# A change to a kernel

A Trainium2 kernel in raw Bass. Each change is traced through the code before it is run; then its result is given, and at the end why.

## The inputs

From the reference program:

~~~python
D_MODEL = 2048
BATCH = 1
SEQ = 128
DEPTH = 1
DEC_BATCH = 1
DEC_SEQ = 512
PAST_LEN = 128
GRID_W = 64
N_MOD = 6
EPS = 1e-6
GLA_HEADS = 4
GLA_DK = D_MODEL // 16
GLA_DV = D_MODEL // 8
GLA_KW = GLA_HEADS * GLA_DK
GLA_VW = GLA_HEADS * GLA_DV
GLA_RANK = 16
GLA_TAU = 16.0
GLA_CHUNK = 64
SWA_HEADS = 16
SWA_KV_HEADS = 4
SWA_GROUP = SWA_HEADS // SWA_KV_HEADS
SWA_HEAD_DIM = 64
SWA_QW = SWA_HEADS * SWA_HEAD_DIM
SWA_KVW = SWA_KV_HEADS * SWA_HEAD_DIM
WINDOW = 128
SWA_BLOCK = 128
ROPE_BASE = 10000.0
N_EXPERTS = 16
EXPERT_FF = D_MODEL // 2
CAPACITY_FACTOR = 2
IN_WIDTHS = (GLA_KW, GLA_KW, GLA_VW, GLA_VW, GLA_RANK, GLA_RANK, SWA_QW, SWA_KVW, SWA_KVW, D_MODEL, D_MODEL)
IN_DIM = 2 * GLA_KW + 2 * GLA_VW + 2 * GLA_RANK + SWA_QW + 2 * SWA_KVW + 2 * D_MODEL
kernel_name = 'hybrid_gla_swa_ec_diffusion_step'
~~~

The reference program's inputs, by name, type and shape:

~~~text
x_prompt: float32 [1, 128, 2048]
x_sample: float32 [1, 512, 2048]
state_gla_fwd: float32 [1, 1, 4, 128, 256]
state_gla_bwd: float32 [1, 1, 4, 128, 256]
cache_k: float32 [1, 1, 128, 4, 64]
cache_v: float32 [1, 1, 128, 4, 64]
c: float32 [1, 2048]
c_ctx: float32 [2048]
w_mod: float32 [1, 2048, 12288]
b_mod: float32 [1, 12288]
g_norm1: float32 [1, 2048]
w_in: float32 [1, 2048, 8736]
w_dec_f: float32 [1, 16, 512]
b_dec_f: float32 [1, 512]
w_dec_b: float32 [1, 16, 512]
b_dec_b: float32 [1, 512]
g_gla: float32 [1, 1024]
attn_sink: float32 [1, 16]
w_branch_a: float32 [1, 1024, 2048]
w_branch_b: float32 [1, 1024, 2048]
w_out: float32 [1, 2048, 2048]
g_norm2: float32 [1, 2048]
w_router: float32 [1, 2048, 16]
w_exp_gate: float32 [1, 16, 2048, 1024]
w_exp_up: float32 [1, 16, 2048, 1024]
w_exp_down: float32 [1, 16, 1024, 2048]
g_final: float32 [2048]
~~~

## The kernel

This version passes the check below. Parts that the changes do not touch are left out, as marked.

~~~python
from contextlib import ExitStack
import numpy as np
import concourse.bass as bass
from concourse import mybir
F32 = mybir.dt.float32
F32R = mybir.dt.float32r
I32 = mybir.dt.int32
U32 = mybir.dt.uint32
ALU = mybir.AluOpType
ACT = mybir.ActivationFunctionType
AX = mybir.AxisListType
ds = bass.ds
P = 128
D = 2048
KT = D // P
LAT, CTX = 512, 128
# ... lines 17 to 19 left out
BANK = 512
GH, GK, GV, RANK = 4, 128, 256, 16
# ... lines 22 to 27 left out
NE, FF = 16, 1024
# ... lines 29 to 31 left out
CAP = CAP_L + CAP_C
COL_GV = 2 * GH * GK
COL_GR = COL_GV + GH * GV
COL_GA = COL_GR + GH * GV
COL_SQ = COL_GA + 2 * RANK
COL_SKV = COL_SQ + SH * HD
COL_GATE_A = COL_SKV + 2 * SKV * HD
COL_GATE_B = COL_GATE_A + D
GA_TILES = 3
SLOTS = 4
SLOT = 2048
# ... lines 43 to 61 left out
EXP_G = 3 * 8
X1_BANKS = (5, 6, 7, 2, 3, 4)
XW = D + 16
PLACE = (0, 3, 1, 4, 2)
ROWS = 3 * 16
ESLOTS = 8
# ... lines 68 to 71 left out
SP = 4
# ... lines 73 to 75 left out
P_OUT = P_GATE + 4 * 48
MOD_ROWS = [[r for r in range(48) if 3 + 24 * (r // 24) + r % 24 * 21 // 24 == k] for k in range(48)]
GATE_PIECES = ((0, KT), (KT, 8), (KT + 8, KT), (2 * KT + 8, 8))
P_EXP = P_OUT + 4 * KT
P_END = P_EXP + NE * EXP_G
# ... lines 81 to 91 left out
    c[:, C_RST:C_RST + TOK] = (np.arange(TOK) % CH != 0)[None, :]
    before = np.where(i[None, :] >= i[:, None], 0.0, -1e30)
    after = np.where(i[None, :] <= i[:, None], 0.0, -1e30)
    c[:, C_SW:C_SW + P] = before
    c[:, C_SW + 2 * P:C_SW + 3 * P] = after
    c[:, C_SW3:C_SW3 + P] = before
    npair = HD // 4
    inv = (np.float32(10000.0) ** (-np.arange(npair, dtype=np.float32) / np.float32(npair))).astype(np.float32)
    tok = np.arange(LAT)
    d = i % HD
    pos = np.where((d < HD // 2)[:, None], (tok // 64)[None, :], (tok % 64)[None, :]).astype(np.float32)
    ang = pos * inv[d % npair][:, None]
    c[:, C_COS:C_COS + LAT] = np.cos(ang)
    c[:, C_SIN:C_SIN + LAT] = np.where((i % (2 * npair) < npair)[:, None], -np.sin(ang), np.sin(ang))
    c[0:CAP_L, C_FLIP:C_FLIP + CAP_L] = np.eye(CAP_L)[::-1]
    c[:, C_FROM] = i // 16 * 256
    return c
U_PLACE = [(5, 0, 3, 0), (6, 0, 4, 0), (5, 1, 3, 0), (6, 1, 4, 0), (5, 0, 7, 3), (6, 0, 8, 4), (5, 1, 7, 3),
           (6, 1, 8, 4), (5, 0, 9, 7)]
TILE_AT = ({4: 0, 0: 1, 1: 2, 2: 3, 3: 4}, {4: 0, 3: 1, 2: 2, 1: 3, 0: 4})
class Chain:
    def __init__(self, eng, sem):
        self.eng, self.sem, self.base, self.n = eng, sem, 0, 0
    def step(self, ins):
        ins.then_inc(self.sem, 1)
        self.n += 1
        self.eng.wait_ge(self.sem, self.base + self.n)
    def enter(self, i, per):
        self.start = self.n
        self.base = i * per
        self.per = per
    def leave(self, count):
        assert self.n - self.start == self.per, (self.n - self.start, self.per)
        self.n = self.start + count * self.per
        self.base = 0
def build(nc, T):
    w_mod = T["w_mod"][0].rearrange("(k p) n -> p k n", p=P)
    w_in = T["w_in"][0].rearrange("(k p) n -> p k n", p=P)
# ... lines 130 to 138 stand in the diff
    y_of = [T["y_sample"][0][t * P:(t + 1) * P, :] for t in range(4)] + [T["y_prompt"][0]]
    mod_dram = nc.dram_tensor("mod_rows", [2, 6 * D], F32, kind="Internal").ap()
    h2_dram = nc.dram_tensor("x1_scaled_rows", [TOK, XW], F32, kind="Internal").ap()
    mT_dram = nc.dram_tensor("merged_T", [P, KT, TOK], F32, kind="Internal").ap()
    y_dram = nc.dram_tensor("y_rows", [TOK, D], F32, kind="Internal").ap()
    def row_bcast(row, n=P):
        return row.partition_broadcast(n)
    with ExitStack() as ctx:
        def sb(name, shape, dt=F32):
            return ctx.enter_context(nc.sbuf_tensor(name, shape, dt))
        def sem(name):
            return ctx.enter_context(nc.semaphore(name))
        ps = ctx.enter_context(nc.psum_tensor("ps", [P, 8, BANK], F32))
        cst = sb("cst", [P, C_END])
        ring = sb("ring", [P, SLOTS, SLOT])
        hT = sb("hT", [P, KT, TOK])
        ar_at = nc.sbuf_base
        ar = sb("ar", [P, 30288])
        modc = sb("modc", [P, BANK])
        cond32 = sb("cond32", [P, KT, 32])
        stat = sb("stat", [P, 2 * NT])
        decay = sb("decay", [P, 4, NCH])
        rs_gla = sb("rs_gla", [P, NT * GH])
        sink = sb("sink", [P, SH])
        soft = sb("soft", [P, 2, 5, GRP])
        aff = sb("aff", [P, 1, NT + 1, 16])
        idxT = sb("idxT", [P, NE + 2], U32)
        gateT = sb("gateT", [P, NE])
        epsb = sb("epsb", [P, 1])
        gidx = sb("gidx", [CAP, 1], U32)
        sidx = sb("sidx", [CAP, 1], U32)
        part = decay
        ident = cst[:, C_ID:C_ID + P]
        def area(at, *dims):
            n = int(np.prod(dims))
            v = ar[:, at:at + n]
            if len(dims) == 2:
# ... lines 176 to 181 left out
        def hT_area(at, n):
            return hT[:, :, :].rearrange("p k t -> p (k t)")[:, at:at + n]
        modrow = area(6 * D, 2, BANK)
        junk = area(8 * D, D)
        xrow = area(9 * D, NT, D)
        cond = area(14 * D, P)
        first_w = area(2560, 4, SLOT)
# ... lines 189 to 228 left out
        x1 = area(0, NT, D)
        gt1 = area(13312, 2, D)
        wtmp = area(27216, NT, BANK)
        xa3 = area(10240, NT, BANK)
        A2c = [hT_area(12 * TOK + 2 * BANK * i, 2 * BANK).rearrange("p (a b) -> p a b", a=2) for i in range(2)]
        arows = cst[:, P:P + D]
# ... lines 235 to 238 left out
        gt2 = area(28240, D)
# ... lines 240 to 253 left out
        xs = area(0, XW)
        xsT = split_area("split_xsT", XW, 2, KT, CAP)
        hidT = split_area("split_hidT", XW + 2560, 2, FT, CAP)
        hid = area(XW + 3840, FF)
        ye = area(XW + 4864, D)
        spE = split_area("split_experts", XW + 6912, SP, 2, SLOT)
        exp_slot = [ring[:, 0, :], ring[:, 1, :]] + [hT_area(i * SLOT, SLOT) for i in range(5)] + [area(XW + 6912 + SP * 2 * SLOT, SLOT)]
        gfin = ring[:, 2, :]
        yrow = [area(0, D), arows, exp_slot[0], exp_slot[1], exp_slot[2]]
        y_part = ring[0:CAP, 3, :]
        last_rows, last_prompt = area(XW, D), area(XW + 6912, D)
# ... lines 265 to 268 left out
        exp_ready = [sem(f"expert_slot_ready{s}") for s in range(ESLOTS)]
        piece_high, piece_ready, piece_used = sem("pieces_high"), sem("pieces_ready"), sem("pieces_used")
# ... lines 271 to 321 left out
        def gate_split(sp, n, q, lo, hi):
            first = GATE_PIECES[q][0]
            def mod_sums(k):
                dve = sp.eng
                for r in MOD_ROWS[first + k]:
                    m, kk = r // 4, r % 4
                    part, row, g = m // 4, r % KT, G_GATE + mod_place(m)
                    v = ring[:, g % SLOTS, kk * BANK:(kk + 1) * BANK]
# ... lines 330 to 343 left out
            sp.pieces(P_GATE + first, n * 48, lambda k: G_GATE + gate_place((first + k) // 4), n * 6,
                      (hT, oT, hT, swT)[q], lo, hi, mod_sums)
        def gate1_rows(dve, i, k):
            for at, place in enumerate(GATE1_AT):
# ... lines 348 to 351 left out
                v = ring[:, g % SLOTS, row % 4 * BANK:(row % 4 + 1) * BANK]
# ... lines 353 to 364 left out
        def out_pieces(sp, eng, n, lo, hi):
            if lo == 0:
                eng.wait_ge(mT_ld, 16 * 3)
            sp.pieces(P_OUT, n * KT, G_OUT, n, hT, lo, min(hi, 12))
            sp.pieces(P_OUT, n * KT, G_OUT, n, mT_last, max(lo, 12), hi)
        units = [(t, g) for pair in (0, 2) for t in range(NT) for g in (pair, pair + 1)]
        def unit_keys(t):
            if t == NT - 1:
                return [(LAT, P)], [NT - 1]
            lo, hi = max(t - 1, 0), min(t + 1, LAT // P - 1)
            return [(lo * P, (hi - lo + 1) * P), (TOK, P)], [*range(lo, hi + 1), NT]
# ... lines 376 to 405 left out
        class Split:
            def __init__(self, eng, high):
                self.eng, self.high = eng, high
            def pieces(self, first, turn, granule, gturn, src, lo, hi, beside=None):
                for k in range(lo, hi):
                    s, g = (first + k) % SP, granule(k) if callable(granule) else granule + k // 4
                    raw = ring[:, g % SLOTS, :].rearrange("p (k n) -> p k n", k=4)[:, k % 4, :]
                    if self.high:
# ... lines 414 to 417 left out
                        self.eng.activation(spX[:, s, 0, :], (src[k] if type(src) is dict else src[:, k, :]), ACT.Copy).then_inc(piece_high, 1)
                    else:
# ... lines 420 to 423 left out
                        self.eng.tensor_tensor(spX[:, s, 1, :], (src[k] if type(src) is dict else src[:, k, :]), spX[:, s, 0, :].bitcast(F32),
                                               ALU.subtract).then_inc(piece_ready, 1)
# ... lines 426 to 437 left out
            def first_tokens(self, k):
# ... lines 439 to 441 left out
                else:
                    self.eng.wait_ge(piece_high, P_A + k + 1)
                    self.eng.tensor_tensor(spX[:, s, 1, :], hT[:, k, :], spX[:, s, 0, :].bitcast(F32), ALU.subtract)\
                        .then_inc(piece_ready, 1)
            def chunk(self, i, lo=0, hi=KT):
                self.pieces(P_A + KT * i, 0, lambda k: chunk_granule(i, k // 4), 0, hT, lo, hi, lambda k: gate1_rows(self.eng, i, k))
        block = ctx.enter_context(nc.Block())
        @block.sync
        def _(sync):
            def load(g, src, dst=None):
# ... lines 452 to 454 left out
                sync.sem_inc(loads_issued, 1)
                out = ring[:, s, :] if dst is None else dst(ring[:, s, :])
                sync.dma_start(out, src).then_inc(slot_ready[s], 16)
            def k4(v):
                return v.rearrange("p (k n) -> p k n", k=4)
            def k2(v):
                return v.rearrange("p (k n) -> p k n", k=2)
            for t in range(NT):
                sync.dma_start(xrow[:, t, :], x_of[t]).then_inc(x_ld[t], 16)
            for q in range(SECTIONS):
                for m in range(2):
                    for j in range(4):
                        cols = slice(m * D + q * BANK, m * D + (q + 1) * BANK)
                        load((G_MOD + 8 * q + 4 * m + j, 0), w_mod[:, 4 * j:4 * j + 4, cols], k4)
                    if m == 0:
                        sync.wait_ge(h_sq, q + 1)
                        sync.dma_start(k4(first_w[:, q, :]), w_in[:, 4 * q:4 * q + 4, 0:BANK]).then_inc(x_ld[q], 16)
            loaded = {"W": 0, "M": 0}
            for at, (kind, i) in enumerate(CHUNK_ORDER):
                block, j = loaded[kind] // 4, loaded[kind] % 4
                loaded[kind] += 1
                col = (0, BANK, 2 * BANK, 3 * BANK, COL_GR, COL_GR + BANK, COL_SKV, COL_SQ, COL_SQ + BANK)[i]
                if kind == "W":
                    load((G_A + at, 0), w_in[:, 4 * j:4 * j + 4, col:col + BANK], k4)
                else:
                    load((G_A + at, 0), w_mod[:, 4 * j:4 * j + 4, 2 * D + block * BANK:2 * D + (block + 1) * BANK], k4)
            with sync.Fori(0, 4) as n:
                for j in range(12):
                    w, at = (w_a, w_b)[j // 6], j % 6
                    if at < 4:
                        src = w_in[:, 4 * at:4 * at + 4, ds(n * BANK + (COL_GATE_A, COL_GATE_B)[j // 6], BANK)]
                    else:
                        src = w[:, 4 * (at - 4):4 * (at - 4) + 4, ds(n * BANK, BANK)]
                    load((G_GATE + gate_place(j), n * 24), src, k4)
                    cols = ds(n * BANK + 5 * D, BANK) if j >= 8 else ds(n * (2 * BANK) + (3 * D + j // 4 * BANK), BANK)
                    load((G_GATE + mod_place(j), n * 24), w_mod[:, 4 * (j % 4):4 * (j % 4) + 4, cols], k4)
            with sync.Fori(0, 4) as n:
# ... lines 492 to 522 stand in the diff
            for at, src in ((0, T["c"][0]), (KT, T["c_ctx"]), (2 * KT, T["b_mod"][0, 0:2 * D]), (4 * KT, T["g_norm1"][0])):
                rows = src.rearrange("(k p) -> k p", p=P)
                pool.dma_start(cond[at:at + rows.shape[0], :], rows).then_inc(rows_ld, 16)
            def mod_load(dst, who, part, s, n=P):
                pool.dma_start(dst, row_bcast(mod_dram[who, part * D:(part + 1) * D], n)).then_inc(s, 16)
            pool.wait_ge(h_m, KT)
            pool.dma_start(cst[:, P:], T["consts"][:, P:]).then_inc(s_cst, 16)
            pool.dma_start(sink[:, :], row_bcast(T["attn_sink"][0])).then_inc(s_cst, 16)
            for who in range(2):
                pool.dma_start(mod_dram[who:who + 1, 2 * D:6 * D], T["b_mod"][0:1, 2 * D:6 * D]).then_inc(mb_ld, 16)
            pool.wait_ge(mb_ld, 32)
            pool.wait_ge(wdec0, 1)
            for dr, (w, b) in enumerate((("w_dec_f", "b_dec_f"), ("w_dec_b", "b_dec_b"))):
                for g in range(GA_TILES):
                    at = 2 * RANK * g + RANK * dr
                    pool.dma_start(wdec[at:at + RANK, dr, :], T[w][0]).then_inc(s_wdec, 16)
                at = 2 * RANK * GA_TILES
                pool.dma_start(wdec[at:at + 1, dr, :], T[b]).then_inc(s_wdec, 16)
            def gate1_sum(i):
                pool.wait_ge(mc_ev, i + 1)
                for who in range(2):
                    pool.dma_start(mod_dram[who, 2 * D + i * BANK:2 * D + (i + 1) * BANK].rearrange("(h n) -> h n", h=2),
                                   modc[64 * who:64 * who + 64:32, 0:2 * P], accum_op=ALU.add).then_inc(mc_st, 16)
            gate1_sum(0)
            pool.wait_ge(g_b, 2 * GH)
            pool.dma_start(glag, row_bcast(T["g_gla"][0])).then_inc(gg_ld, 16)
            pool.wait_ge(piece_used, SP + 4 * KT)
            def load_state(s):
                h, dr = s // 2, s % 2
                src = T["state_gla_bwd" if dr else "state_gla_fwd"][0, 0, h]
                pool.dma_start(state_in[dr][h % 2], src).then_inc(st_ld[dr][h % 2], 16)
            for s in range(4):
                load_state(s)
            for s in range(2 * GH):
                h, dr = s // 2, s % 2
                pool.wait_ge(s_up, 9 * s + 2)
                pool.dma_start(T["ns_bwd" if dr else "ns_fwd"][0, 0, h], st[:, dr, 9, :]).then_inc(st_out[dr], 16)
                if s + 4 < 2 * GH:
# ... lines 561 to 566 left out
            kc = T["cache_k"][0, 0].rearrange("s h d -> s h d")
# ... lines 568 to 570 left out
            pool.dma_start(svr[:, NT, :], T["cache_v"][0, 0].rearrange("s h d -> s (h d)")).then_inc(kv_ld, 16)
            pool.wait_ge(k_dup, 2 * NT + 1)
            pool.wait_ge(pj_ev, NT * 8)
            pool.dma_start(T["nk"][0, 0].rearrange("s h d -> s (h d)"), krow_out).then_inc(kv_st, 16)
            pool.dma_start(T["nv"][0, 0].rearrange("s h d -> s (h d)"), svr[:, NT - 1, :]).then_inc(kv_st, 16)
            for i in range(1, 4):
                gate1_sum(i)
            def mod_sum(n, part):
                pool.wait_ge(mc_ev, 3 * n + part + 5)
                at = 5 * D + n * BANK if part == 2 else 3 * D + (2 * n + part) * BANK
# ... lines 581 to 583 left out
            for n in range(4):
# ... lines 585 to 591 left out
                if n == 3:
                    pool.wait_ge(piece_ready, P_GATE + 3 * 48 + GATE_PIECES[3][0])
# ... lines 594 to 603 left out
            pool.dma_start(arows[0:2, :], mod_dram[:, 4 * D:5 * D]).then_inc(ar_ld, 16)
            for half in range(4):
                cols = slice(half * BANK, (half + 1) * BANK)
                g = g2_half[0:2, :]
                pool.dma_start(g, row_bcast(T["g_norm2"][0, cols], 2)).then_inc(ar_ld, 16)
                pool.wait_ge(ar_ld, 16 * (half + 2))
                pool.tensor_scalar(arows[0:2, cols], arows[0:2, cols], 1.0, None, ALU.add).then_inc(ar_f, 1)
                pool.wait_ge(ar_f, 2 * half + 1)
                pool.tensor_tensor(arows[0:2, cols], arows[0:2, cols], g, ALU.mult).then_inc(ar_f, 1)
                pool.wait_ge(ar_f, 2 * half + 2)
            pool.dma_start(mod_dram[:, 4 * D:5 * D], arows[0:2, :]).then_inc(ar_st, 16)
# ... lines 615 to 617 left out
            pool.dma_start(wrt[:, :, 0:NE], T["w_router"][0].rearrange("(k p) e -> p k e", p=P)).then_inc(wr_ld, 16)
# ... lines 619 to 621 left out
            def scale2_chunk(n):
                if n >= 2:
                    pool.wait_ge(x1_sc, NT * (n - 1))
                for who in range(2):
                    at = 4 * D + n * BANK
# ... lines 627 to 639 left out
            for who in range(2):
                pool.dma_start(shift_rows[KT * who:KT * who + KT, :], mod_dram[who, 3 * D:4 * D].rearrange("(k p) -> k p", p=P))\
# ... lines 642 to 652 left out
            r_out = h2_dram.rearrange("(t p) d -> p t d", p=P)[:, :, D:XW]
# ... lines 654 to 657 left out
            def gather(col):
                pool.tensor_copy(gidx[:, :], col).then_inc(gi_cp, 1)
            def gather_rows():
                pool.indirect_dma_start(xs[0:CAP, :], None, h2_dram, bass.IndirectOffsetOnAxis(ap=gidx[:, :], axis=0))\
# ... lines 662 to 675 left out
            pool.dma_start(gfin, row_bcast(T["g_final"])).then_inc(gf_ld, 16)
# ... lines 677 to 683 left out
            with pool.Fori(0, NE - 2) as e:
                pool.wait_ge(xs_tr, e + 2)
                pool.wait_ge(xs_ld, e * 16 + 32)
                gather(idxT[0:CAP, ds(e + 2, 1)])
# ... lines 688 to 690 left out
                pool.tensor_copy(sidx[:, :], idxT[0:CAP, ds(e, 1)]).then_inc(pool_step, 1)
# ... lines 692 to 707 left out
            for t in range(2, NT):
                pool.wait_ge(piece_ready, (NE - 1) * EXP_G + (P_EXP + 16 + t - 2 + 1))
# ... lines 710 to 725 left out
        def _(pe):
            def slot(first, turn):
                s = first % SLOTS
                pe.wait_ge(slot_ready[s], turn * 16 + 16 * (first // SLOTS + 1))
                return ring[:, s, :]
# ... lines 731 to 734 left out
            pe.transpose(ps[:, 4, 0:n], cond[0:n, :], ident[0:n, 0:n]).then_inc(s_condT, 1)
            def h_transposes(t):
                pe.wait_ge(h_row, t + 1)
                for q in range(4):
                    if t:
                        pe.wait_ge(h_cp, 4 * (t - 1) + q + 1)
                    for k in range(4 * q, 4 * q + 4):
                        mm = pe.transpose(ps[:, q, (k % 4) * P:(k % 4 + 1) * P],
                                          xrow[:, t, k * P:(k + 1) * P], ident)
# ... lines 744 to 746 left out
            def first_granules(section, upto):
                nonlocal n_first
                while n_first < 8 * section + upto:
# ... lines 750 to 752 left out
                    v = slot(G_MOD + n_first, 0)
# ... lines 754 to 760 left out
            def mod_transposes(section, m):
                pe.wait_ge((mr_a, mr_d)[m], section + 1)
                for b in range(4):
                    mm = pe.transpose(ps[:, 6 + m, b * P:(b + 1) * P], modrow[:, m, b * P:(b + 1) * P], ident)
# ... lines 765 to 769 left out
            def gate1_sum(i, bank, lo):
# ... lines 771 to 773 left out
                for q in range(4):
                    mm = pe.matmul(ps[32 * q:32 * q + 32, bank, lo:lo + 2 * P], gate1_ones,
# ... lines 776 to 778 left out
            def product(first, turn, n_k, bank_free, done, between=None):
                for k in range(n_k):
                    s = (first + k) % SP
                    pe.wait_ge(piece_ready, turn + (first + k + 1))
# ... lines 783 to 793 left out
            def product_T(first, turn, bank_free, done, between=None):
                for k in range(KT):
                    s = (first + k) % SP
                    pe.wait_ge(piece_ready, turn + (first + k + 1))
# ... lines 798 to 815 left out
            def chunks(first, count, rows):
                with pe.Fori(0, count) as c:
                    def bank_free(b):
                        pe.wait_ge(pj_ev, c * NT + (NT * first + b + 1))
                    if rows:
# ... lines 821 to 837 left out
            for k0 in range(0, KT, GA_TILES):
                for bank, lo, n in ((6, 0, LAT), (7, LAT, CTX)):
                    for k in range(k0, min(k0 + GA_TILES, KT)):
                        at = 2 * RANK * (k - k0)
                        mm = pe.matmul(ps[at:at + 2 * RANK, bank, 0:n], gaw[:, k, :], hT[:, k, lo:lo + n],
# ... lines 843 to 870 left out
            def key_transposes(s, part):
# ... lines 872 to 876 left out
                for t, i in at.items():
                    if i // 4 == part:
                        mm = pe.transpose(ps[:, 4, (i % 4) * P:(i % 4 + 1) * P], kd[:, t * P:(t + 1) * P], ident)
# ... lines 880 to 890 left out
            def state_products(s, lo, hi):
                h, dr = s // 2, s % 2
                for u in range(lo, hi):
# ... lines 894 to 896 left out
                    bank, half, _, freed = U_PLACE[u]
# ... lines 898 to 903 left out
                    pe.matmul(ps[:, bank, half * GV:(half + 1) * GV],
# ... lines 905 to 962 left out
            for i in (4, 5, 6):
                def bank_free(b):
                    pe.wait_ge(pj_ev, NT * i + b + 1)
                def with_gated_rows(k):
                    c, b = i - 5, k - 2
                    if c >= 0 and 0 <= b < NT:
                        pe.wait_ge(gr_o, c * NT + b + 1)
                        pe.wait_ge(gr_cp, c * NT + b + 1 + (b == 0))
                        for q in range(4):
                            mm = pe.transpose(ps[:, 5 + b % 2, q * P:(q + 1) * P], onr[:, b, q * P:(q + 1) * P], ident)
# ... lines 973 to 977 left out
            def k_transposes(g):
# ... lines 979 to 984 left out
                for t in range(NT + 1):
                    mm = pe.transpose(ps[:, 6 + t // 4, (t % 4) * P:(t % 4 + 1) * P],
                                      skr[:, t, g * 2 * HD:(g + 1) * 2 * HD], ident)
# ... lines 988 to 1019 left out
            for u, (t, g) in enumerate(units):
                _, blocks = unit_keys(t)
                first = first_block[u]
                def p_transposes(i):
# ... lines 1024 to 1027 left out
                    for j in range(GRP):
                        mm = pe.transpose(ps[:, 4 + (first + i) % 2, j * P:(j + 1) * P],
                                          S_of(u)[:, j, i * P:(i + 1) * P], ident)
                    mm.then_inc(pt_pe, 1)
                def values(i):
# ... lines 1033 to 1035 left out
                    for half in range(2):
                        lo = half * HD
                        mm = pe.matmul(ps[lo:lo + HD, 6, 0:2 * P], svr[:, blocks[i], g * HD:(g + 1) * HD],
                                       pT_of(u, i).rearrange(
                                           "p (c e q) -> p c e q", c=2, e=2)[:, :, half, :],
# ... lines 1041 to 1053 left out
            def merged_transpose(n, b, sums):
# ... lines 1055 to 1058 left out
                for q in range(4):
                    mm = pe.transpose(ps[:, 5 + b % 3, q * P:(q + 1) * P], mrow[:, b, q * P:(q + 1) * P], ident)
# ... lines 1061 to 1110 left out
            pe.transpose(ps[:, 7, 0:2 * KT], shift_rows[0:2 * KT, :], ident[0:2 * KT, 0:2 * KT]).then_inc(n2_tr, 1)
            def x1_transposes(c, t):
                i = NT * c + t
                pe.wait_ge(x1_sc, i + 1)
                bank = X1_BANKS[i % 6]
                if i < 6:
                    if bank < NT:
                        pe.wait_ge(wo_rd, 4 * NT + bank + 1)
                    if bank == 7:
# ... lines 1120 to 1122 left out
                for j in range(4):
                    v = x1[:, t, (4 * c + j) * P:(4 * c + j + 1) * P] if c < 3 else xa3[:, t, j * P:(j + 1) * P]
                    mm = pe.transpose(ps[:, bank, j * P:(j + 1) * P], v, ident)
                mm.then_inc(n2_tr, 1)
            def logits(c):
# ... lines 1128 to 1131 left out
                for bank, lo, hi in ((1, LAT, TOK + 2), (0, 0, LAT)):
                    for g in range(4):
                        mm = pe.matmul(ps[32 * g:32 * g + 32, bank, 0:hi - lo], wrt[:, 4 * c + g, :], x1T[c][:, g, lo:hi],
                                       start=(c == 0), stop=(c == 3), skip_group_check=True)
                    if bank == 0 or c == 3:
# ... lines 1137 to 1141 left out
            chunk_transposes(1)
            logits(0)
            chunk_transposes(2)
            logits(1)
            chunk_transposes(3)
            logits(2)
            logits(3)
            def logit_sum(t):
                return pe.matmul(ps[:, 2, PLACE[t] * NE:(PLACE[t] + 1) * NE], lgT[:, t * P:(t + 1) * P], group_sum,
                                 start=True, stop=True)
            pe.wait_ge(lg_cp, 1)
            pe.wait_ge(n2_cp, 4 * NT + 1)
            for who in range(2):
                pe.matmul(ps[:, 2, (NT + who) * NE:(NT + who + 1) * NE],
                          lgT[:, TOK + who:TOK + who + 1].to_broadcast([P, P]), group_sum, start=True, stop=True)
            logit_sum(4)
            pe.wait_ge(lg_cp, 2)
            for t in range(4):
                mm = logit_sum(t)
            mm.then_inc(lr_pe, 1)
            pe.wait_ge(af_r, 1)
            for i in range(2):
                mm = pe.transpose(ps[0:ROWS, 5, i * P:(i + 1) * P], aff[:, 0, 3 * i:3 * i + 3, :].rearrange("p t e -> p (t e)"), ident)
            mm.then_inc(af_tr, 1)
            def turned_rows(i, v):
                pe.transpose(ps[0:CAP_L, 7, i * ROWS:(i + 1) * ROWS], v[0:ROWS, 0:CAP_L], ident[0:ROWS, 0:ROWS]).then_inc(tk_tr, 1)
            def prompt_rows(i, v):
                return pe.matmul(ps[CAP_L:CAP, 7, i * ROWS:(i + 1) * ROWS], v[0:ROWS, 0:CAP_C], ident[0:ROWS, 0:ROWS],
                                 start=True, stop=True)
            pe.wait_ge(tk_d, 1)
            turned_rows(0, vals)
            prompt_rows(0, vals)
            pe.wait_ge(tk_d, 2)
            turned_rows(1, idxf)
            pe.wait_ge(tk_d, 3)
            pe.matmul(ps[0:CAP_L, 6, 0:2 * NE], flip, tkT[0:CAP_L, :, NE:2 * NE], start=True, stop=True).then_inc(tk_tr, 1)
            mm = prompt_rows(1, idxf)
# ... lines 1179 to 1193 stand in the diff
                pe.wait_ge(n2_h, i + 1)
                xs_transposes(lo, hi, done, 4)
            def expert_pe(e, last):
                def gate_up(j, n, kks):
                    bank, k0, s = 2 * (j // 8), 2 * (j % 8), j % SP
                    for kk in kks:
                        k = k0 + kk
                        for x, w in ((0, 0), (0, 1), (1, 0)):
                            for i in n:
                                col = kk * FF + i * BANK
                                mm = pe.matmul(ps[0:CAP, bank + i, :], xsT[:, x, k, :], spE[:, s, w, col:col + BANK],
                                               start=(k == 0 and x == w), stop=(k == KT - 1 and x == 1))
                    return mm
                pe.wait_ge(xs_l, e + 1)
                for j in range(16):
                    pe.wait_ge(piece_ready, e * EXP_G + (P_EXP + j + 1))
                    if j < 15:
                        gate_up(j, (0, 1), (0, 1)).then_inc(piece_used, 1)
                    else:
                        gate_up(j, (0,), (0, 1)).then_inc(up_half, 1)
                        gate_up(j, (1,), (0, 1)).then_inc(piece_used, 1)
                pe.wait_ge(hd_r, 2 * e + 1)
                hid_transposes(0)
                pe.wait_ge(hd_s, e + 1)
                if not last:
                    pe.wait_ge(n2_h, e + 4)
                    xs_transposes(0, 12, xs_first)
                pe.wait_ge(hd_r, 2 * e + 2)
                hid_transposes(1)
                pe.wait_ge(ye_r, e + 1)
                if last:
                    pe.wait_ge(y_sq, 2)
                def down(k, n, x, w):
                    return pe.matmul(ps[0:CAP, 4 + n, :], hidT[:, x, k, :], spE[:, (16 + k) % SP, w, n * BANK:(n + 1) * BANK],
                                     start=(k == 0 and x == w), stop=(k == FT - 1 and x == 1))
                for k in range(FT):
                    pe.wait_ge(piece_ready, e * EXP_G + (P_EXP + 16 + k + 1))
# ... lines 1231 to 1248 left out
        def _(act):
# ... lines 1250 to 1260 left out
            for t in range(NT):
                act.wait_ge(x_ld[t], 16)
                ch.step(act.activation(junk, xrow[:, t, :], ACT.Square, accum_out=stat[:, t:t + 1]))
                act.activation(stat[:, NT + t:NT + t + 1], stat[:, t:t + 1], ACT.Sqrt, scale=1.0 / D,
# ... lines 1265 to 1274 left out
            def gate1_copy(i, bank, lo):
# ... lines 1276 to 1278 left out
                act.activation(modc[:, 0:2 * P], ps[:, bank, lo:lo + 2 * P], ACT.Copy).then_inc(mc_ev, 1)
# ... lines 1280 to 1503 left out
            ch.step(act.activation(stat[:, NT:NT + 1], epsb[:, :], ACT.Sqrt))
            act.wait_ge(n2_tr, 1)
            shifts = ps[:, 7, 0:2 * KT].rearrange("p (w k) -> p k w", w=2)
            for c in range(4):
                to = x1T[c][:, :, TOK:TOK + 2] if c < 3 else kept
                a = act.activation(to, shifts[:, 4 * c:4 * c + 4, :], ACT.Copy)
            ch.step(a)
            act.sem_inc(n2_cp, 1)
            def copy_x1T(c):
                for t in range(NT):
                    i = NT * c + t
                    act.wait_ge(n2_tr, i + 2)
                    act.activation(x1T[c][:, :, t * P:(t + 1) * P],
                                   ps[:, X1_BANKS[i % 6], :].rearrange("p (k t) -> p k t", k=4), ACT.Copy).then_inc(n2_cp, 1)
            copy_x1T(0)
            copy_x1T(1)
            copy_x1T(2)
            act.wait_ge(lg_pe, 1)
            act.activation(x1T[3][:, :, TOK:TOK + 2], kept[:, :, :], ACT.Copy)
            copy_x1T(3)
            act.wait_ge(n2_sq, 1)
            act.activation(stat[:, NT:2 * NT], stat[:, 0:NT], ACT.Sqrt, scale=1.0 / D, bias=epsb[:, :]).then_inc(n2_sq, 1)
            act.wait_ge(lg_pe, 4)
            act.activation(lgT[:, LAT:TOK + 2], ps[:, 1, 0:CTX + 2], ACT.Copy).then_inc(lg_cp, 1)
            act.wait_ge(lg_pe, 5)
            act.activation(lgT[:, 0:LAT], ps[:, 0, :], ACT.Copy).then_inc(lg_cp, 1)
            act.wait_ge(af_e, 1)
            act.activation(aff[:, 0, 0:NT], aff[:, 0, 0:NT], ACT.Exp).then_inc(af_e, 1)
            act.wait_ge(x1_st, 16 * 4)
            act.wait_ge(n2_st, 16 * 6)
            def copy_xs(lo, hi):
                for dst, src in xs_parts[lo:hi]:
                    a = act.activation(xsT[:, 0, dst:dst + src.shape[1], :], src, ACT.Copy)
                a.then_inc(xs_h, 1)
            def copy_hid(e, half):
                act.wait_ge(hd_tr, 2 * e + (half + 1))
                dst, src = hid_parts[half]
                act.activation(hidT[:, 0, dst:dst + 4, :], src, ACT.Copy).then_inc(hd_h, 1)
# ... lines 1542 to 1548 stand in the diff
            for i, done in enumerate((tk_tr, xs_first, xs_tr)):
                act.wait_ge(done, 1 if i else 5)
                dst, src = first_xs_parts[i]
                act.activation(xsT[:, 0, dst:dst + src.shape[1], :], src, ACT.Copy).then_inc(xs_h if i else af_cp, 1)
            def y_square(t):
                act.wait_ge(y_ld[t], 16 * GH // 2 + 16 if t < 4 else 16)
                if t < 2:
                    act.wait_ge(ye_r, NE)
                    junk = ps[:, 4:8, :]
                else:
                    act.wait_ge(hd_cp, 2 * NE)
                    junk = ps[:, 0:4, :]
                ch.step(act.activation(junk.rearrange("p b n -> p (b n)"), yrow[t], ACT.Square, accum_out=stat[:, t:t + 1]))
                act.activation(stat[:, NT + t:NT + t + 1], stat[:, t:t + 1], ACT.Sqrt, scale=1.0 / D,
                               bias=epsb[:, :]).then_inc(y_sq, 1)
            def expert_act(e, last):
                split_expert(e, AHEAD, 13)
                act.wait_ge(piece_used, e * EXP_G + (SP + P_EXP + 8))
                act.activation(hid[0:CAP, :], ps[0:CAP, 0:2, :].rearrange("p b n -> p (b n)"), ACT.Silu).then_inc(hd_s, 1)
                if last:
                    split_expert(e, 13, 16)
                    y_square(0)
                    split_expert(e, 16, 17)
                    y_square(1)
                    split_expert(e, 17, 19)
                else:
                    split_expert(e, 13, 19)
                copy_hid(e, 0)
                copy_hid(e, 1)
                if last:
                    split_expert(e, 19, 21)
                    for t in range(2, NT):
                        y_square(t)
                        split_expert(e, 19 + t, 20 + t)
                    return
                act.wait_ge(xs_first, e + 2)
                copy_xs(0, 2)
                split_expert(e, 19, 20)
                act.wait_ge(xs_tr, e + 2)
                copy_xs(2, 3)
                split_expert(e, 20, EXP_G)
# ... lines 1590 to 1598 left out
            act.activation(part[0:CAP, 1, 1:2], part[0:CAP, 0, 1:2], ACT.Sqrt, scale=1.0 / D,
                           bias=epsb[0:CAP, :]).then_inc(hd_h, 1)
        @block.vector
        def _(dve):
# ... lines 1603 to 1643 left out
            for section in range(SECTIONS):
                lo, hi = 4 * section, 4 * section + 4
# ... lines 1646 to 1649 left out
                for k in range(lo, hi):
                    if k > lo:
                        sp.first_weights(k)
                    if k + 1 < hi:
# ... lines 1654 to 1702 left out
            def intra_masks(s, part):
# ... lines 1704 to 1712 left out
                if dr and part:
                    ch.step(a)
                    both = aTm[:, h % 2, :].rearrange("p (t q) -> p t q", t=NT)
                    a = dve.scalar_tensor_tensor(both, ident.unsqueeze(1).to_broadcast([P, NT, P]), 1.0, both,
                                                 ALU.add, ALU.mult)
                a.then_inc(at_cp, 1)
            def state_chain(s, lo, hi):
# ... lines 1720 to 1723 left out
                for u in range(lo, hi):
                    c = order[u]
                    bank, half, made, _ = U_PLACE[u]
                    U = ps[:, bank, half * GV:(half + 1) * GV]
# ... lines 1728 to 1736 left out
                    src, dst = (8, 9) if u == 1 else (u - 2, u - 1)
                    before = state_in[dr][h % 2] if u == 2 else st[:, dr, src, :]
# ... lines 1739 to 1741 left out
            def out_copies(h):
                for i, b in enumerate((2, 1, 0)):
                    n = 1 if b == 2 else 2
                    src = ps[:, b, 0:n * GV].rearrange("p (t v) -> p t v", t=n)
                    dve.wait_ge(o_pe, 3 * (2 * h + 1) + i + 1)
                    dve.tensor_copy(og[:, h, 2 * b:2 * b + n, :], src).then_inc(o_ev, 1)
# ... lines 1748 to 1838 left out
            for u in range(len(units)):
# ... lines 1840 to 1844 left out
                if u == n_units - 2:
                    ch.step(dve.tensor_tensor(group_sum, ident[:, 0:NE], ident[:, 32:32 + NE], ALU.add))
                    for i in range(2, 4):
                        ch.step(dve.tensor_tensor(group_sum, group_sum, ident[:, 32 * i:32 * i + NE], ALU.add))
# ... lines 1849 to 1924 left out
            for who, lo, hi in ((0, 0, 2), (1, 2, 3), (0, 3, 5)):
                shift = ps[:, 2, (NT + who) * NE:(NT + who + 1) * NE].unsqueeze(1).to_broadcast([P, hi - lo, NE])
                ch.step(dve.tensor_tensor(a0[:, lo:hi, :], a0[:, lo:hi, :], shift, ALU.add))
# ... lines 1928 to 1955 left out
            ch.step(dve.tensor_tensor(tkI[0:CAP_L, :], tkI[0:CAP_L, :], turned[:, 1, :], ALU.add))
            dve.tensor_copy(gidx[0:CAP_L, :], tkI[0:CAP_L, 0:1])
            dve.wait_ge(tk_tr, 4)
            dve.tensor_copy(gidx[CAP_L:CAP, :], ps[CAP_L:CAP, 7, 5 * NE:5 * NE + 1]).then_inc(gi_cp, 1)
            ch.step(dve.tensor_copy(tkT[CAP_L:CAP], ps[CAP_L:CAP, 7, 0:2 * ROWS].rearrange("p (v c) -> p v c", v=2)))
            dve.tensor_copy(idxT[0:CAP_L, 0:NE], tkI[0:CAP_L, 0:NE])
            dve.tensor_copy(idxT[CAP_L:CAP, 0:NE], tkT[CAP_L:CAP, 1, 2 * NE:]).then_inc(tk_cp, 1)
            ch.step(dve.tensor_scalar(tkP[0:CAP_C, :], ps[0:CAP_C, 7, 2 * ROWS + ROWS - 1:3 * ROWS], -float(LAT), None, ALU.add))
            dve.memset(idxT[:, NE:NE + 1], 0).then_inc(tk_cp, 1)
            dve.wait_ge(tk_cp, 2)
            dve.tensor_copy(idxT[0:CAP_C, NE:NE + 1], tkP[0:CAP_C, :]).then_inc(tk_cp, 1)
            dve.tensor_tensor(gateT[0:CAP_L, :], first[:, 0, :], turned[:, 0, :], ALU.max)
            dve.tensor_copy(gateT[CAP_L:CAP, :], tkT[CAP_L:CAP, 0, 2 * NE:]).then_inc(tk_cp, 1)
            def low_xs(some_parts):
                for dst, src in some_parts:
                    n = src.shape[1]
                    a = dve.tensor_tensor(xsT[:, 1, dst:dst + n, :], src, xsT[:, 0, dst:dst + n, :].bitcast(F32),
                                          ALU.subtract)
                return a
            def hid_product(half):
                cols = slice(half * BANK, (half + 1) * BANK)
                dve.tensor_tensor(hid[0:CAP, cols], hid[0:CAP, cols], ps[0:CAP, 2 + half, :], ALU.mult).then_inc(hd_r, 1)
            def low_hid(e, half):
                dve.wait_ge(hd_h, 2 * e + (half + 1))
                dst, src = hid_parts[half]
                dve.tensor_tensor(hidT[:, 1, dst:dst + 4, :], src, hidT[:, 0, dst:dst + 4, :].bitcast(F32),
                                  ALU.subtract).then_inc(hd_cp, 1)
            def low_expert(e, lo, hi):
                for j in range(lo, hi):
                    s = j % SP
                    dve.wait_ge(piece_high, e * EXP_G + (P_EXP + j + 1))
                    dve.tensor_tensor(spE[:, s, 1, :], exp_slot[j % ESLOTS], spE[:, s, 0, :].bitcast(F32), ALU.subtract)\
                       .then_inc(piece_ready, 1)
            def norm_xs(lo, hi):
                v = xs[0:CAP, lo:hi]
                dve.scalar_tensor_tensor(v, v, xs[0:CAP, D:D + 1], arows[0:CAP, lo:hi], ALU.mult, ALU.add).then_inc(n2_h, 1)
            dve.wait_ge(br_ld, 64)
            dve.wait_ge(ga_is, 1)
            low_expert(0, 0, 2)
            dve.wait_ge(xs_ld, 16)
            norm_xs(0, 768)
            norm_xs(768, 1536)
            norm_xs(1536, D)
            dve.wait_ge(af_cp, 2)
            low_xs(first_xs_parts[:1]).then_inc(xs_l, 1)
            low_expert(0, 2, AHEAD)
            dve.wait_ge(xs_h, 2)
            low_xs(first_xs_parts[1:])
            def y_scale(t):
                dve.wait_ge(gf_ld, 16)
                dve.wait_ge(y_sq, t + 1)
                r = stat[:, NT + t:NT + t + 1]
                ch.step(dve.reciprocal(r, r))
                dve.scalar_tensor_tensor(yrow[t], yrow[t], r, gfin, ALU.mult, ALU.mult).then_inc(y_r, 1)
            def last_expert_dve(e):
                low_expert(e, AHEAD, 17)
                y_scale(0)
                low_expert(e, 17, 18)
                dve.wait_ge(hd_s, e + 1)
                dve.wait_ge(up_half, e + 1)
                hid_product(0)
                dve.wait_ge(piece_used, e * EXP_G + (SP + P_EXP + 16))
                hid_product(1)
                low_hid(e, 0)
                low_expert(e, 18, 19)
                low_hid(e, 1)
                low_expert(e, 19, 20)
                y_scale(1)
                for t in range(2, NT):
                    low_expert(e, 18 + t, 19 + t)
                    if t > 2:
                        y_scale(t - 1)
                low_expert(e, 23, EXP_G)
                y_scale(NT - 1)
                dve.wait_ge(ye_free, e + 1)
                dve.wait_ge(xs_ld, 16 * (NE + 1))
                def add_part(n):
                    cols = slice(n * BANK, (n + 1) * BANK)
                    dve.wait_ge(ye_r, NE + n + 1)
                    dve.tensor_tensor(ye[0:CAP, cols], ye[0:CAP, cols], y_part[:, cols], ALU.add).then_inc(hd_r, 1)
                for n in range(4):
                    cols = slice(n * BANK, (n + 1) * BANK)
# ... lines 2038 to 2057 left out
            def expert_dve(e):
                low_expert(e, AHEAD, 10)
                dve.wait_ge(xs_ld, e * 16 + 32)
                norm_xs(0, D)
# ... lines 2062 to 2065 left out
                dve.wait_ge(piece_used, e * EXP_G + (SP + P_EXP + 16))
# ... lines 2067 to 2075 left out
                low_expert(e, 20, EXP_G)
                low_expert(e + 1, 0, AHEAD)
                dve.wait_ge(piece_used, e * EXP_G + (SP + P_EXP + EXP_G))
                dve.wait_ge(g2_ld, 32)
                dve.wait_ge(ye_free, e + 1)
                dve.scalar_tensor_tensor(ye[0:CAP, :], ps[0:CAP, 4:8, :].rearrange("p b n -> p (b n)"),
                                         gateT[0:CAP, ds(e, 1)], gt2[0:CAP, :], ALU.mult, ALU.mult).then_inc(ye_r, 1)
# ... lines 2083 to 2085 left out
INS = ["x_prompt", "x_sample", "state_gla_fwd", "state_gla_bwd", "cache_k", "cache_v", "c", "c_ctx", "w_mod", "b_mod",
       "g_norm1", "w_in", "w_dec_f", "b_dec_f", "w_dec_b", "b_dec_b", "g_gla", "attn_sink", "w_branch_a",
       "w_branch_b", "w_out", "g_norm2", "w_router", "w_exp_gate", "w_exp_up", "w_exp_down", "g_final"]
OUTS = [("y_prompt", (1, CTX, D)), ("y_sample", (1, LAT, D)), ("ns_fwd", (1, 1, GH, GK, GV)),
        ("ns_bwd", (1, 1, GH, GK, GV)), ("nk", (1, 1, CTX, SKV, HD)), ("nv", (1, 1, CTX, SKV, HD))]
def kernel(**inputs):
# ... lines 2092 to 2096 left out
    T = {name: nc.dram_tensor(name, a.shape, F32, kind="ExternalInput").ap() for name, a in arrays.items()}
    for name, shape in OUTS:
        T[name] = nc.dram_tensor(name, shape, F32, kind="ExternalOutput").ap()
    build(nc, T)
    r = run_bass_kernel_spmd(nc, [arrays], core_ids=[0])
    return tuple(r.results[0][name] for name, _ in OUTS)
~~~

## The check

Each version is built for the chip and then run in the instruction-level simulator with its race detector on. The run must end, and the outputs must be finite and agree with the reference within bounds. A version can fail by a data race, a semaphore race, a deadlock, NaN or inf, wrong values, a read of memory that it has not written, or a refusal by the build. The simulator fills memory that was never written with NaN and refuses most reads of bytes that still belong to an earlier tile.

## Change 1, to the kernel above

~~~diff
--- before.py
+++ after.py
@@ -130,9 +130,9 @@
     w_a = T["w_branch_a"][0].rearrange("(k p) n -> p k n", p=P)
     w_b = T["w_branch_b"][0].rearrange("(k p) n -> p k n", p=P)
     w_out = T["w_out"][0].rearrange("(k p) n -> p k n", p=P)
-    w_eg = T["w_exp_gate"][0].rearrange("e (g p k) n -> e g p k n", p=P, k=2)
-    w_eu = T["w_exp_up"][0].rearrange("e (g p k) n -> e g p k n", p=P, k=2)
-    w_ed = T["w_exp_down"][0].rearrange("e (k p) n -> e p k n", p=P)
+    w_eg = T["w_exp_gate"][0]
+    w_eu = T["w_exp_up"][0]
+    w_ed = T["w_exp_down"][0]
     x_lat, x_ctx = T["x_sample"][0], T["x_prompt"][0]
     x_of = [x_lat[t * P:(t + 1) * P, :] for t in range(4)] + [x_ctx]
     x_out = [T["y_sample"][0], T["y_prompt"][0]]
@@ -492,31 +492,31 @@
                 for j in range(4):
                     load((G_OUT + j, n * 4), w_out[:, 4 * j:4 * j + 4, ds(n * BANK, BANK)], k4)
             def expert(e, j):
-                sync.wait_ge(piece_ready, e * EXP_G + (P_EXP + j + 1 - ESLOTS))
+                sync.wait_ge(piece_ready, e * EXP_G + (P_EXP + j + (2 if j % ESLOTS < 6 else 1) - ESLOTS))
                 sync.sem_inc(loads_issued, 1)
-                at, out = ds(e, 1), exp_slot[j % ESLOTS]
-                if j < 16:
-                    src = (w_eg, w_eu)[j // 8][at, j % 8, :, :, :].squeeze(0)
-                    sync.dma_start(k2(out), src).then_inc(exp_ready[j % ESLOTS], 16)
-                else:
-                    sync.dma_start(out, w_ed[at, :, j - 16, :].squeeze(0)).then_inc(exp_ready[j % ESLOTS], 16)
+                at, slot = ds(e, 1), j % ESLOTS
+                two = slot < 6
+                assert not (two and slot % 2)
+                out = (ring[:, 0:2, :].rearrange("p s n -> p (s n)") if slot == 0 else hT_area((slot - 2) * SLOT, 2 * SLOT)) if two else exp_slot[slot]
+                w, rows, per = ((w_eg, w_eu)[j // 8], 2 * P, 2) if j < 16 else (w_ed, P, 1)
+                lo, n = slot * rows, 2 if two else 1
+                src = w[at, lo:lo + n * rows, :].squeeze(0).rearrange("(p k) n -> p k n", k=n * per)
+                sync.dma_start(out.rearrange("p (k n) -> p k n", k=n * per), src).then_inc(exp_ready[slot], 16)
             sync.wait_ge(slot_used, SLOTS + G_OUT + 16)
-            for j in range(2):
-                expert(0, j)
+            def experts(e, lo, hi):
+                for j in range(lo, hi):
+                    if j % ESLOTS not in (1, 3, 5):
+                        expert(e, j)
+            experts(0, 0, 2)
             sync.wait_ge(piece_used, SP + P_EXP)
-            for j in range(2, 5):
-                expert(0, j)
+            experts(0, 2, 4)
             sync.wait_ge(x1_sc, 4 * NT)
-            for j in range(5, 7):
-                expert(0, j)
+            experts(0, 4, 7)
             sync.wait_ge(xs_ld, 16)
             with sync.Fori(0, NE - 1) as e:
-                for j in range(7, EXP_G):
-                    expert(e, j)
-                for j in range(7):
-                    expert(e + 1, j)
-            for j in range(7, EXP_G):
-                expert(NE - 1, j)
+                experts(e, 7, EXP_G)
+                experts(e + 1, 0, 7)
+            experts(NE - 1, 7, EXP_G)
         @block.gpsimd
         def _(pool):
             pool.dma_start(cst[:, 0:P], T["consts"][:, 0:P]).then_inc(rows_ld, 16)
@@ -1179,15 +1179,19 @@
             mm = pe.transpose(ps[0:CAP_C, 7, 2 * ROWS:3 * ROWS], idxf[0:ROWS, 0:CAP_C], ident[0:ROWS, 0:ROWS])
             mm.then_inc(tk_tr, 1)
             def xs_transposes(lo, hi, done, bank=0):
-                v = xs[0:CAP, 0:D].rearrange("r (g p k) -> r g k p", g=8, k=2)
+                four = xs[0:CAP, 0:3 * 4 * P].rearrange("r (g p k) -> r g k p", g=3, k=4)
+                two = xs[0:CAP, 3 * 4 * P:D].rearrange("r (g p k) -> r g k p", g=2, k=2)
                 for k in range(lo, hi):
-                    mm = pe.transpose(ps[:, bank + k // 6, (k % 6) * CAP:(k % 6 + 1) * CAP], v[:, k // 2, k % 2, :],
+                    column = four[:, k // 4, k % 4, :] if k < 12 else two[:, k // 2 - 6, k % 2, :]
+                    mm = pe.transpose(ps[:, bank + k // 6, (k % 6) * CAP:(k % 6 + 1) * CAP], column,
                                       ident[0:CAP, 0:CAP])
                 mm.then_inc(done, 1)
             def hid_transposes(half):
                 for k in range(4):
-                    col = (4 * half + k) * P
-                    mm = pe.transpose(ps[:, 2 + half, k * CAP:(k + 1) * CAP], hid[0:CAP, col:col + P], ident[0:CAP, 0:CAP])
+                    at = 4 * half + k
+                    pair = hid[0:CAP, at // 2 * 2 * P:(at // 2 + 1) * 2 * P].rearrange("r (p k) -> r k p", k=2)
+                    rows = pair[:, at % 2, :] if at < 6 else hid[0:CAP, at * P:(at + 1) * P]
+                    mm = pe.transpose(ps[:, 2 + half, k * CAP:(k + 1) * CAP], rows, ident[0:CAP, 0:CAP])
                 mm.then_inc(hd_tr, 1)
             pe.wait_ge(af_cp, 1)
             for i, (lo, hi, done) in enumerate(((0, 6, tk_tr), (6, 12, xs_first), (12, KT, xs_tr))):
@@ -1542,7 +1546,7 @@
             def split_expert(e, lo, hi):
                 for j in range(lo, hi):
                     s = j % SP
-                    act.wait_ge(exp_ready[j % ESLOTS], e * (16 * EXP_G // ESLOTS) + 16 * (j // ESLOTS + 1))
+                    act.wait_ge(exp_ready[(0, 0, 2, 2, 4, 4, 6, 7)[j % ESLOTS]], e * (16 * EXP_G // ESLOTS) + 16 * (j // ESLOTS + 1))
                     act.wait_ge(piece_used, e * EXP_G + (P_EXP + j + 1))
                     act.activation(spE[:, s, 0, :], exp_slot[j % ESLOTS], ACT.Copy).then_inc(piece_high, 1)
             split_expert(0, 0, AHEAD)
~~~

### Trace

1. The diff, hunk by hunk.
- Hunk 1: `w_eg`, `w_eu`, `w_ed` lose their rearranges and become `[e, rows, n]`.
- Hunk 2a: `expert` loads slots (0,1), (2,3), (4,5) in one DMA each. It touches `ring[:, 0:2]`, `hT_area`, `exp_slot[6]`, `exp_slot[7]`, the `piece_ready` wait, `exp_ready[slot]` and `loads_issued`.
- Hunk 2b: `experts` skips odd slots 1, 3, 5. The prologue split moves from (2,5),(5,7) to (2,4),(4,7).
- Hunk 3a: `xs_transposes` reads `xs` columns through `four` and `two`.
- Hunk 3b: `hid_transposes` reads `hid` through `pair`.
- Hunk 4: `split_expert` waits on `exp_ready[(0,0,2,2,4,4,6,7)[j % 8]]`.

2. Destinations. Do the pairs cover the slots that ACT and DVE read?
- `exp_slot` is ring 0, ring 1, `hT_area(i*SLOT)` for i = 0..4 (slots 2..6), then an `ar` area.
- Slot 0: `ring[:, 0:2]` flattened is 4096 contiguous floats, slots 0 and 1.
- Slot 2: `hT_area(0, 4096)` covers slots 2 and 3. Slot 4: `hT_area(4096, 4096)` covers slots 4 and 5.
- `expert` is called only for slots 0, 2, 4, 6, 7, so the assert holds. No allocation is added.

3. Gate and up layout. `rows` = 256, `per` = 2, row width FF = 1024.
- j=0: rows 0:512, k=4. Partition p, index kk holds row 4p+kk. Destination `[128, 4, 1024]` equals the source shape.
- Slot 0 holds kk 0 and 1; slot 1 holds kk 2 and 3.
- `gate_up` uses `k0 = 2*(j % 8)` and `col = kk*FF`, so tile k=0..3 has row 4p+k.
- j=2: lo=512, tiles 4..7 hold row 512+4p+(k−4). j=4: lo=1024, tiles 8..11.
- `four[:, k//4, k%4, :]` is column g·512+4p+k%4. That matches for k<12.
- j=6: lo=1536, n=1, k=2, row 1536+2p+kk. j=7: lo=1792, ends at 2048.
- `two[:, k//2−6, k%2]`: k=12 gives g=0, column 1536+2p; k=15 gives g=1, column 1792+2p+1. These match.
- j=8..15 use `w_eu` with the same slot arithmetic. The contraction pairs every row with its column.

4. Down layout. `rows` = 128, `per` = 1, width 2048.
- j=16: rows 0:256, k=2. Slot 0 has row 2p, slot 1 has row 2p+1.
- `pair[:, at % 2, :]` for at=0,1 is `hid` column 2p+at.
- j=20: lo=512, at=4,5, columns 512+2p+(at%2).
- j=22: lo=768, k=1, row 768+p, and `hid[:, 768:896]`. j=23: rows 896:1024. For at=6,7, `pair` is formed in range and unused.
- `down(k)` reads `spE[(16+k) % SP]` with `hidT[:, x, k]`; the values agree.

5. Operand legality. The transposes now read `xs` with step 4 and `hid` with step 2. Both are fp32 SBUF, with partitions from dim 0 and later steps inside the row. The Trainium skill, page "SBUF — State Buffer", states that later dims are element steps along the partition, which fits. The PSUM outputs are unchanged. Each DMA has 128 partitions outermost, a contiguous last dim, no cast, and is issued from sync.

6. `exp_ready` counts. Each of slots 0, 2, 4, 6, 7 gets three DMAs per expert, 48 in all, which equals `16*EXP_G // ESLOTS`.
- e=0, j=1 waits `exp_ready[0]` ≥ 16; j=9 waits ≥ 32. e=15, j=21 waits `exp_ready[4]` ≥ 768, the 48th load.
- Can two DMAs on one semaphore be in flight? The load for j=8 waits `piece_ready` ≥ P_EXP+2, which follows ACT's waits at 16 for j=0 and j=1. So the earlier load has landed.
- Semaphores 1, 3, 5 now get no increments. Whether a left-out line waits on them is not shown.

7. Slot reuse in steady state. `low_expert(j)` raises `piece_ready` to e·24+P_EXP+j+1, after `piece_high` shows ACT's read.
- Pair j needs pieces j−8 and j−7 consumed, that is P_EXP+j−6, and the wait is j+2−8.
- Singles need j−7, and the wait is j+1−8.
- `expert(e+1, 0)` waits e·24+P_EXP+18, after piece 17 in slot 1. Reuse is ordered.

8. Deadlock? A pair load waits one piece longer than before. Load j=8 needs low pieces 0 and 1, whose loads came earlier. In the loop, load 16 needs piece 9, loaded with 8; load e+1,4 needs piece 21, loaded with 20. Every wait points to a piece at least seven behind, so no cycle forms.

9. Prologue, ring and slots 2, 3. `experts(0,0,2)` follows `slot_used` ≥ SLOTS+G_OUT+16 and waits P_EXP−6, where old j=1 waited P_EXP−6 as well. `experts(0,2,4)` follows `piece_used` ≥ SP+P_EXP and waits P_EXP−4. hT columns 0..4096 are written after the out pieces are used.

10. Prologue, slots 4, 5. Slot 4 moves later, behind `x1_sc` ≥ 4·NT. Slot 5 is hT 6144..8192.
- `A2c[i]` starts at 12·TOK. With TOK = 640 (NT·P, LAT+CTX), that is 7680..9728, inside slots 5 and 6.
- The pair load writes 4096..8192 after `sync.wait_ge(x1_sc, 4 * NT)`, the wait guarding `A2c`. Had the split stayed at (2,5), the pair would have been issued ahead of that wait; `experts(0, 2, 4)` avoids that.
- Does the delay block anything? Piece 4 now needs `x1_sc` = 20. ACT's first `split_expert(0, 0, AHEAD)` stands after `copy_x1T(3)`, whose transposes already wait for `x1_sc` = 20. No cycle follows.

11. `loads_issued`. Increments per expert fall from 24 to 15: per group of eight, five loads. Over 16 experts that is 144 fewer. The ring loads before `G_OUT+16` keep their counts. No printed line waits on `loads_issued`; any waiter is in left-out lines.

12. Last expert. `yrow[2..4]` are slots 0, 1, 2.
- The Pool line waits `piece_ready` ≥ 15·24+P_EXP+16+t−2+1: t=2 gives +17 (piece 16, slot 0), t=3 gives +18, t=4 gives +19.
- The last writes into those slots are the pair loads j=16 and j=18, landed before pieces 16 and 18 are split.
- Does a y load into slot 0 meet the pair DMA still writing slot 1? ACT's wait is for the full 16 of that one DMA, so both halves have landed. Slot 3 beside slot 2 is disjoint, hT 2048..4096. Later loads j=20, 22, 23 touch slots 4..7 only.
- `gfin` and `y_part` are ring 2 and 3, outside `ring[:, 0:2]`.

13. Weighing. Layouts match for all 16 gate/up tiles and 8 down tiles, counts agree, and reuse is guarded. The riskiest new access is the slot 4/5 pair overwriting `A2c` in hT, closed by `sync.wait_ge(x1_sc, 4 * NT)` ahead of `experts(0, 4, 7)`. What remains open lies in unseen waiters on `loads_issued` or the odd `exp_ready`. The forecast is a pass.

Verdict before the run: it passes the check (chance of passing: 80 in 100).

### Result

The version failed with a data race.

~~~text
RaceCondition: Single-core race (core 0)
READ(ar) without proper synchronization with prior op WRITE(ar) which is DVE instruction #2115, but this READ is only synchronized with DVE instructions through #2114.
Prior Instruction I-15219 : DVE TensorScalarPtr out=[dt.float32@ar_set+768:[[30288, 80], [1, 768]]] in=[dt.float32@ar_set+768:[[30288, 80], [1, 768]], dt.float32@ar_set+2048:[[30288, 80], [1, 1]], dt.float32@cst_set+896:[[3009, 80], [1, 768]]] op0=AluOpType.mult reverse0=False op1=AluOpType.add reverse1=False apply_transpose=False is_tensor_scalar_addr=False is_scalar_tensor_tensor=True is_tensor_tensor_scan=False negate_second_output=False  update:S[xs_normed]++1
Current Instruction I-8286 :  PE Matmult out=[dt.float32@ps_set+2368:[[4096, 128], [1, 80]]] in=[dt.float32@cst_set:[[3009, 80], [1, 80]], dt.float32@ar_set+512:[[30288, 80], [4, 128]]] start_tensor_calc=True stop_tensor_calc=True is_transpose=True tile_size=(128, 128) tile_position=(0, 0) 
~~~

## Trying a fix

The message's read is a PE transpose of `xs` at offset 512 with step 4 and count 128, columns 512 to 1020: `k = 4` under the new `four` view. The prior write, DVE #2115, is `norm_xs(768, 1536)`; the PE has only waited for #2114, `norm_xs(0, 768)`. The first group in PE's loop takes `k` 0 to 5 after `n2_h` reaches 1. The old pairs of 256 columns kept these six inside 768; the change's `four` spreads `k` 4 to 7 over 512 to 1023. One repair is to make the first signal cover 1024 columns. Moving the boundary between the first two norms does so, keeping the `n2_h` count and the PE waits. Groups two and three then end at 1536 and 2048, as signalled. Later experts norm all of `xs` at once; `hid_transposes(0)` stays inside the first 512 columns and needs no change.

~~~diff
--- before.py
+++ after.py
@@ -1998,6 +1998,6 @@
             low_expert(0, 0, 2)
             dve.wait_ge(xs_ld, 16)
-            norm_xs(0, 768)
-            norm_xs(768, 1536)
+            norm_xs(0, 1024)
+            norm_xs(1024, 1536)
             norm_xs(1536, D)
             dve.wait_ge(af_cp, 2)
~~~

The first norm now finishes every column that `k` 0 to 5 read, and the second writes only 1024 to 1535, which those transposes never touch. Three increments of `n2_h` remain, the three ranges still cover `xs` once, and no wait or space changes. What stays open is a second fault behind the first: a left-out waiter on `loads_issued` or on an odd `exp_ready`. That risk is modest. Chance of passing: 87 in 100.

The patched version passed the check.

The pass confirms that widening the first staged norm to 1024 columns closes the reported race, though the patched version was not run on a chip. This cures the fault: each of the three transpose groups now reads only columns that its count covers. The loads in pairs stay whole. The first group gives up its start before columns 768 to 1023 are normalised. No other printed place needs the same mend.

## Why change 1 failed

The rule, which comes from the code, is that the count waited on must cover every column that a group reads. Before the change, `k` 0 to 5 took three groups of 256 columns, exactly the first staged norm.

A chip is exposed too. The Trainium skill, page "Trainium Architecture — The Big Picture", states that engines synchronise only through semaphores, so the transposes may take unnormalised columns between 768 and 1021 (not run).

The trace in hindsight. Steps 3 and 5 visited `xs_transposes` but checked only values and legality. Step 3 says of `four`: "That matches for k<12", and step 5 checks the step-4 operand. No step asked which wait covers those `xs` columns. The trace assumed that the existing waits still fit the new footprint.

Both sides were printed: the loop over `(0, 6, tk_tr), (6, 12, xs_first), (12, KT, xs_tr)` with `pe.wait_ge(n2_h, i + 1)`, and the three staged `norm_xs` calls.

Step 13 therefore named the wrong riskiest access, and it was false in placing what remained open in unseen waiters on `loads_issued` or the odd `exp_ready`. The patched version passed without a change to either. The counts in steps 6, 7 and 11 recount correctly.

To carry over. When a change regroups or restrides the columns that an engine reads, recompute the column range of each waited group. Set it against the ranges of the staged writes whose semaphore count that group waits on, prologue code included.
